# A change to a kernel

A Trainium2 kernel in Tile. Each change is traced through the code before it is run; then its result is given, and at the end why.

## The inputs

From the reference program:

~~~python
D_MODEL = 1024
BATCH = 1
SEQ = 512
DEPTH = 2
HEAD_DIM = 64
N_HEADS_A = D_MODEL // (2 * HEAD_DIM)
N_HEADS_B = D_MODEL // (2 * HEAD_DIM)
N_KV_B = N_HEADS_B // 4
N_HEADS_C = D_MODEL // HEAD_DIM
WINDOW_B = 128
DILATION_PAIRS = ((128, 1), (512, 4), (2048, 16))
BLOCK = 128
D_FF = 4 * D_MODEL
EPS = 1e-6
EVEN_IN_WIDTH = 3 * N_HEADS_A * HEAD_DIM + N_HEADS_B * HEAD_DIM + 2 * N_KV_B * HEAD_DIM
EVEN_MIX_WIDTH = (N_HEADS_A + N_HEADS_B) * HEAD_DIM
ODD_IN_WIDTH = 3 * N_HEADS_C * HEAD_DIM + N_HEADS_C
ODD_MIX_WIDTH = N_HEADS_C * HEAD_DIM
kernel_name = "hybrid_dilated_swa_sink_fox_sqrelu"
_drawn_inputs = setup_inputs
def setup_inputs(seed: int = 0) -> dict:
    key = jax.random.key(seed)
    ks = jax.random.split(key, 18)
    n_even = (DEPTH + 1) // 2
    n_odd = DEPTH // 2
    d = D_MODEL
    def nrm(k, shape, fan_in):
        return jax.random.normal(k, shape, jnp.float32) * fan_in ** -0.5
    def gain(k, shape):
        return 1.0 + 0.02 * jax.random.normal(k, shape, jnp.float32)
    return {
        "x": jax.random.normal(ks[0], (BATCH, SEQ, d), jnp.float32),
        "g_mix": gain(ks[1], (DEPTH, d)),
        "g_mlp": gain(ks[2], (DEPTH, d)),
        "w_in_even": nrm(ks[3], (n_even, d, EVEN_IN_WIDTH), d),
        "a_q_gain": gain(ks[4], (n_even, HEAD_DIM)),
        "a_k_gain": gain(ks[5], (n_even, HEAD_DIM)),
        "b_q_gain": gain(ks[6], (n_even, HEAD_DIM)),
        "b_k_gain": gain(ks[7], (n_even, HEAD_DIM)),
        "b_sinks": 0.5 * jax.random.normal(ks[8], (n_even, N_HEADS_B), jnp.float32),
        "w_out_even": nrm(ks[9], (n_even, EVEN_MIX_WIDTH, d), EVEN_MIX_WIDTH),
        "w_in_odd": nrm(ks[10], (n_odd, d, ODD_IN_WIDTH), d),
        "b_forget": jax.random.uniform(ks[11], (n_odd, N_HEADS_C), jnp.float32, 2.0, 6.0),
        "c_q_gain": gain(ks[12], (n_odd, HEAD_DIM)),
        "c_k_gain": gain(ks[13], (n_odd, HEAD_DIM)),
        "w_out_odd": nrm(ks[14], (n_odd, ODD_MIX_WIDTH, d), ODD_MIX_WIDTH),
        "w_up": nrm(ks[15], (DEPTH, d, D_FF), d),
        "w_down": nrm(ks[16], (DEPTH, D_FF, d), D_FF),
    }
def setup_inputs(seed=0):
    import zlib
    import numpy as np
    out = dict(_drawn_inputs(seed))
    spreads = {}
    factors = {'g_mix': 4.632,
     'a_q_gain': 8.0,
     'a_k_gain': 8.0,
     'b_q_gain': 8.0,
     'b_k_gain': 8.0,
     'c_q_gain': 8.0,
     'c_k_gain': 8.0,
     'b_sinks': 64.0}
    for name, (base, spread) in spreads.items():
        noise = np.random.default_rng([zlib.crc32(name.encode()), seed]).standard_normal(out[name].shape)
        drawn = base * np.exp(spread * noise) if base else spread * noise
        out[name] = __import__('jax').numpy.asarray(drawn.astype(out[name].dtype))
    for name, factor in factors.items():
        out[name] = (out[name] * factor).astype(out[name].dtype)
    return out
~~~

## The kernel

This version passes the check below. Parts that the changes do not touch are left out, as marked.

~~~python
from contextlib import ExitStack
import numpy as np
import concourse.bass as bass
import concourse.tile as tile
from concourse import mybir
from concourse.masks import make_identity
F32 = mybir.dt.float32
F32R = mybir.dt.float32r
BF16 = mybir.dt.bfloat16
I32 = mybir.dt.int32
AF = mybir.ActivationFunctionType
OP = mybir.AluOpType
AX = mybir.AxisListType
PSUM = bass.MemoryType.PSUM
P = 128
S = 512
D = 1024
DC = D // P
NT = S // P
FF = 4096
HD = 64
EPS = 1e-6
BIG = 1e30
HA = 8
HC = 16
RAW = 4
NHI = 7
NLO = 7
PAT_OP = (('pool', 'pool'), ('pool', 'dve'), ('pool', 'dve'), ('act', 'pool'))
SQ = (4, 4, 5, 5, 6, 6, 7, 7, 10)
R = 6
PAT_START = (('act', 'dve'), ('act', 'dve'))
WARM = 24
PSC = 'ggga'
GRAIN = 4
PRE = 0
STARTPIN = 4
JPIN = 1
PEPIN = True
XL = ((0, 0, 256), (0, 256, 512), (1, 0, 512), (1, 0, 0))
SQP = 5
SENG_W = 'vvvv'
FIN15 = (0, 0, 1, 3, 5)
REST = 11
UNP = True
LD1 = 6
PRE0 = 3
LS = 2
FIN = (0, 0, 1, 1, 2)
FIND = (0, 3, 7, 12, 17)
SCALE = (12, 14, 16, 18)
FIN12 = (0, 5)
RPL = 22
SC3 = (1, 3, 5, 7)
STATS = 3
PINS = 'pgva'
TENG = 'vvvv'
BANKS = {'pA': 4, 'pB': 4}
SKEW = 200
LAGS = (1, 1, 1)
PAT_MLP = (("act", "dve"),)
PAT_ATT = (('pool', 'dve'), ('pool', 'pool'))
YLO = 'dve'
SSQ = "vector"
def trunk(ctx, tc, x, g_mix, g_mlp, w_in_even, a_q_gain, a_k_gain, b_q_gain, b_k_gain, b_sinks,
# ... lines 66 to 68 left out
    consts = ctx.enter_context(tc.tile_pool(name="consts", bufs=1))
    small = ctx.enter_context(tc.tile_pool(name="small", bufs=2))
    act = ctx.enter_context(tc.tile_pool(name="act", bufs=14))
    wp = ctx.enter_context(tc.tile_pool(name="wp", bufs=3))
    ps = ctx.enter_context(tc.tile_pool(name="ps", bufs=1, space=PSUM))
    dram = ctx.enter_context(tc.tile_pool(name="dram", bufs=1, space=bass.MemoryType.DRAM))
    def bank(tag, name):
        return ps.tile([P, 512], F32, tag=tag, bufs=BANKS[tag], name=name)
    def slot(name):
        return act.tile([P, 2, 512], F32R, tag="act", name=name)
    def acc_slot(name):
        return act.tile([P, 2, 512], F32, tag="acc", bufs=4, name=name)
    ident = consts.tile([P, P], F32, name="ident")
    make_identity(nc, ident)
    identb = consts.tile([P, P], BF16, name="identb")
    nc.vector.tensor_copy(identb, ident)
    ones = consts.tile([P, P], F32, name="ones")
    nc.vector.memset(ones, 1.0)
    warm = consts.tile([P, 1], F32, name="warm")
    nc.scalar.activation(warm, ones[:, :1], AF.Exp)
    gcol = consts.tile([P, 40], F32, name="gcol")
    gg = consts.tile([P, 3], F32, name="gg")
    nsink = consts.tile([P, HA], F32, name="nsink")
    bfor = consts.tile([P, HC], F32, name="bfor")
    maskb = consts.tile([P, P], BF16, name="maskb")
# ... lines 94 to 96 left out
    xsp = dram.tile([DC // 2, P, 2, 512], F32, name="xsp")
    csp = dram.tile([HC, S], F32, name="csp")
    rcol = consts.tile([P, NT], F32, name="rcol")
    ecol = consts.tile([P, NT], F32, name="ecol")
    cnt = {"hi": 0, "start": STARTPIN}
    def rsqrt_small(dst, v):
        n = v.shape[2]
        y, t1 = (small.tile([P, NT * 8], F32, tag=f"rsq{i}", name="rsq")[:, :NT * n]
                 .rearrange("p (t h) -> p t h", h=n) for i in range(2))
        b = small.tile([P, NT * 8], I32, tag="rsqb", name="rsqb")[:, :NT * n].rearrange("p (t h) -> p t h", h=n)
        nc.vector.tensor_scalar(b, v.bitcast(I32), 1, None, op0=OP.logical_shift_right)
        nc.vector.tensor_scalar(y.bitcast(I32), b, -1.0, float(0x5f3759df), op0=OP.mult, op1=OP.add)
        for k in range(3):
            nc.vector.scalar_tensor_tensor(t1, v, -0.5, y, op0=OP.mult, op1=OP.mult)
            nc.vector.tensor_mul(t1, t1, y)
            nc.vector.scalar_tensor_tensor(dst if k == 2 else y, t1, 1.5, y, op0=OP.add, op1=OP.mult)
    def col_stats(ms):
        v = small.tile([P, NT], F32, tag="msv", name="msv")
        nc.vector.tensor_scalar(v, ms, 1.0 / D, EPS, op0=OP.mult, op1=OP.add)
        nc.vector.tensor_scalar_mul(ecol, v, EPS)
        rsqrt_small(rcol.unsqueeze(2), v.unsqueeze(2))
    def in_order(m):
        if cnt["start"]:
            tc.keep_in_program_order(m)
    def split(dst_h, dst_l, src, eng, lo="dve"):
        if eng == "act":
            in_order(nc.scalar.copy(dst_h, src))
        elif eng == "pool":
            nc.gpsimd.tensor_scalar(dst_h, src, 1.0, 1.0, op0=OP.mult, op1=OP.mult)
        else:
            nc.vector.tensor_copy(dst_h, src)
        in_order((nc.gpsimd if lo == "pool" else nc.vector).tensor_sub(dst_l, src, dst_h.bitcast(F32)))
    def scale_split(dst_h, dst_l, src, g):
        in_order(nc.scalar.activation(dst_h, src, AF.Copy, scale=g))
        in_order(nc.vector.scalar_tensor_tensor(dst_l, src, g, dst_h.bitcast(F32), op0=OP.mult, op1=OP.subtract))
    def mm3(o, wh, wl, xh, xl, start, stop, pin=False, more=False):
        m = nc.tensor.matmul(o, wh, xh, start=start, stop=False, skip_group_check=more)
        if pin:
            tc.keep_in_program_order(m)
        nc.tensor.matmul(o, wl, xh, start=False, stop=False, skip_group_check=more)
        nc.tensor.matmul(o, wh, xl, start=False, stop=stop, skip_group_check=more)
    def parts(src, eng):
        shape = list(src.shape)
        hi = wp.tile(shape, F32R, tag="whi", bufs=NHI, name="whi")
        lo = wp.tile(shape, F32R, tag="wlo", bufs=NLO, name="wlo")
        split(hi, lo, src, *eng)
        return hi, lo
    def load_w(srcs, w, kw, pat):
        raw = wp.tile([P, kw, w], F32, tag="wraw", bufs=RAW, name="wraw")
        for k, c, src in srcs:
            n, m = src.shape
            nc.sync.dma_start(raw[:, k:k + n // P, c:c + m], src.rearrange("(k p) c -> p k c", p=P))
        m = max(512 // w, 1)
        res = []
        for k in range(0, kw, m):
            cnt["hi"] += 1
            hi, lo = parts(raw[:, k:min(k + m, kw)], pat[cnt["hi"] % len(pat)])
            res += [(hi[:, j], lo[:, j]) for j in range(min(m, kw - k))]
        return res
    def layer_attention(li, hT, w_in, w_out, stats=None):
        with ExitStack() as c2:
            ap = c2.enter_context(tc.tile_pool(name=f"att{li}", bufs=1, reuse_waits="tile"))
            if li == 0:
                dist = ap.tile([P, 512], mybir.dt.float16, tag="dist", name="dist")
                lt = ap.tile([P, 512], F32, tag="lt", name="lt")
                lb = ap.tile([P, 256], BF16, tag="lb", name="lb")
            vset = [ap.tile([P, NT, 4, P], F32R, tag=f"v{i}", name=f"v{i}") for i in range(2)]
            p3 = ap.tile([P, 2, 512], F32R, tag="PT3", name="PT3")
            nc.gpsimd.memset(p3[:, :, 256:384].bitcast(F32), 0.0)
            def project(cols, use, pat=PAT_ATT, ahead=False):
                n = sum(b - a for a, b in cols)
                outs = [bank("pA", f"pj{t}") for t in range(NT)]
                pairs = 0
                kw = 4 if n == 256 else 2
                w = 1024 // kw if n <= 512 and n in (256, 512) else n
                for k0 in range(0, DC, kw):
                    srcs, o = [], 0
                    for a, b in cols:
                        srcs.append((0, o, w_in[k0 * P:(k0 + kw) * P, a:b]))
                        o += b - a
                    ws = load_w(srcs, w, kw, pat)
                    if ahead:
                        yield 0
                    last = k0 + kw == DC
                    for m in range(NT if last else kw):
                        for k, t in ([(k0 + kk, m) for kk in range(kw)] if last else [(k0 + m, t) for t in range(NT)]):
                            kk = k - k0
                            o = outs[t][:, :n]
                            ts = slice(t * P, (t + 1) * P)
                            xh, xl = hT[k][:, 0, ts], hT[k][:, 1, ts]
                            hi, lo = ws[kk]
                            nc.tensor.matmul(o, xh, hi[:, :n], start=k == 0, stop=False)
                            nc.tensor.matmul(o, xh, lo[:, :n], start=False, stop=False)
                            nc.tensor.matmul(o, xl, hi[:, :n], start=False, stop=k == DC - 1)
                            pairs += 1
                            if pairs % GRAIN == 0:
                                yield GRAIN / 32 * n
                use(outs)
                yield 0
            def norm_heads(outs, nh, sq_tag="sq", sq_bufs=1 + li):
                w = nh * HD
                qk = [ap.tile([P, 2, 512], F32, tag="qk", bufs=4, name="qk") for _ in range(2)]
                ss = small.tile([P, NT, 8], F32, tag="ss", name="ss")
                for t in range(NT):
                    q = qk[t // 2][:, t % 2, :w]
                    nc.scalar.copy(q, outs[t][:, :w])
                    sq = ap.tile([P, 512], F32, tag=sq_tag, bufs=sq_bufs, name="sq")
                    nc.scalar.activation(sq[:, :w], outs[t][:, :w], AF.Square)
                    nc.vector.reduce_sum(ss[:, t, :nh], sq[:, :w].rearrange("p (h d) -> p h d", d=HD), axis=AX.X)
                v = small.tile([P, NT, 8], F32, tag="ssv", name="ssv")
                nc.vector.scalar_tensor_tensor(v[:, :, :nh], ss[:, :, :nh], 1.0 / HD,
                                               ecol.unsqueeze(2).to_broadcast([P, NT, nh]), op0=OP.mult, op1=OP.add)
                rs = small.tile([P, NT, 8], F32, tag="rs", name="rs")
                rsqrt_small(rs[:, :, :nh], v[:, :, :nh])
                for t in range(NT):
                    q = qk[t // 2][:, t % 2, :w].rearrange("p (h d) -> p h d", d=HD)
                    nc.vector.tensor_mul(q, q, rs[:, t, :nh].unsqueeze(2).to_broadcast([P, nh, HD]))
                return qk
            def head_T(qk, off):
                pt = bank("pB", "qkT")
                for t in range(NT):
                    nc.tensor.transpose(pt[:, t * P:(t + 1) * P], qk[t // 2][:, t % 2, off:off + P], ident)
                return pt
            def prep_q(qk, off):
                pt = head_T(qk, off)
                both = act.tile([P, 2, 512], F32R, tag="acc", bufs=4, name="qs")
                nc.scalar.copy(both[:, 0], pt)
                nc.vector.tensor_sub(both[:, 1], pt, both[:, 0].bitcast(F32))
                q = ap.tile([P, 2, 512], F32R, tag="Q", bufs=2, name="Q")
                for h in range(2):
                    r = slice(h * HD, (h + 1) * HD)
                    r2 = slice((1 - h) * HD, (2 - h) * HD)
                    nc.sync.dma_start(q[r, h].bitcast(F32), both[r, 0].bitcast(F32))
                    nc.sync.dma_start(q[r2, h].bitcast(F32), both[r, 1].bitcast(F32))
                return q
            def prep_k(qk, off, g):
                pt = head_T(qk, off)
                both = act.tile([P, 2, 512], F32R, tag="acc", bufs=4, name="ks")
                scale_split(both[:, 0], both[:, 1], pt, g)
                ks = []
                for h in range(2):
                    k = ap.tile([P, 2, 512], F32R, tag="K", bufs=3, name="K")
                    r = slice(h * HD, (h + 1) * HD)
                    for r2 in (r, slice((1 - h) * HD, (2 - h) * HD)):
                        nc.sync.dma_start(k[r2].bitcast(F32), both[r].bitcast(F32))
                    ks.append(k)
                return ks
            def prep_v(outs, off, nh, i):
                V = vset[i % 2]
                for t in range(NT):
                    src = outs[t][:, off:off + nh * HD].rearrange("p (h d) -> p h d", d=HD)
                    scale_split(V[:, t, :nh, :HD], V[:, t, :nh, HD:], src, rcol[:, t:t + 1])
                return V
            def scores(q, k, j, kind, h, pr):
                bias = ap.tile([P, 512], F32, tag="bias", bufs=2, name="bias")
                if kind == "a":
                    nc.vector.scalar_tensor_tensor(bias, dist, -8.0 * float(slopes[HA + h]), lt, op0=OP.mult, op1=OP.add)
                elif kind == "b":
                    nc.vector.scalar_tensor_tensor(bias[:, :256], dist[:, 256:], -8.0 * float(slopes[h]), lb,
                                                   op0=OP.mult, op1=OP.add)
                else:
                    nc.sync.dma_start(bias, csp[h:h + 1, :].to_broadcast([P, S]))
                negm = small.tile([P, NT], F32, tag="negm", name="negm")
                den = small.tile([P, NT], F32, tag="den", name="den")
                rden = small.tile([P, NT], F32, tag="rden", name="rden")
                ps_ = []
                for i in range(NT):
                    qs = q[:, j, i * P:(i + 1) * P]
                    s = bank("pB", "S")
                    if kind == "b":
                        k0 = max(i - 1, 0) * P
                        n, nv = 256, (P if i == 0 else 256)
                    else:
                        k0 = 0
                        nv = (i + 1) * P
                        n = max(nv, 256)
                    nc.tensor.matmul(s[:, :n], qs, k[:, 0, k0:k0 + n], start=True, stop=False)
                    nc.tensor.matmul(s[:, :n], qs, k[:, 1, k0:k0 + n], start=False, stop=kind != "c")
                    if kind == "c":
                        nc.tensor.matmul(s[:, i * P:(i + 1) * P], identb, maskb, start=False, stop=True)
                        b = bias[:, :nv]
                    elif kind == "a":
                        b = bias[:, 384 - i * P:512]
                    else:
                        b = bias[:, 256 - nv:256]
                    p = ap.tile([P, (i + 1) * P + (4 if i < 2 else 0)], F32, tag=f"P{i}", bufs=2, name="P")
                    ne = nv
                    if kind == "b":
                        nc.gpsimd.tensor_copy(p[:, nv:nv + 1], nsink[:, h:h + 1])
                        ne = nv + 1
                    nc.vector.tensor_tensor_reduce(
                        out=p[:, :nv], in0=s[:, :nv], in1=b, op0=OP.add, op1=OP.min, scale=-0.125,
                        scalar=nsink[:, h:h + 1] if kind == "b" else 3e38, accum_out=negm[:, i:i + 1])
                    nc.scalar.activation(p[:, :ne], p[:, :ne], AF.Exp, scale=-1.0, bias=negm[:, i:i + 1],
                                         accum_out=den[:, i:i + 1])
                    pr.append(p)
                    ps_.append(p[:, :nv])
                    if i >= 2:
                        i0 = 0 if i == 2 else 3
                        nc.vector.reciprocal(rden[:, i0:i + 1], den[:, i0:i + 1])
                        for n in range(i0, i + 1):
                            if PSC[n] == "a":
                                nc.scalar.activation(ps_[n], ps_[n], AF.Copy, scale=rden[:, n:n + 1])
                            else:
                                nc.gpsimd.tensor_scalar(ps_[n], ps_[n], rden[:, n:n + 1], 1.0, op0=OP.mult, op1=OP.mult)
                    yield
            def values(pr, kind, V, vs, yf, j):
                pts = []
                for c in range(NT):
# ... lines 306 to 312 left out
                    if c < 2:
                        d = ap.tile([P, 2, 512 - c * P], F32R, tag=f"PT{c}", bufs=1, name="PT")
# ... lines 315 to 327 left out
                for n_, c in enumerate((0, 2, 1, 3) if kind == "b" else (0, 1, 2, 3)):
                    rhs, cols = pts[c]
                    for part in range(2):
                        nc.tensor.matmul(po[:, cols], V[:, c, vs], rhs[:, part], start=n_ == 0 and part == 0,
                                         stop=n_ == 3 and part == 1, skip_group_check=True)
                r = slice(j * HD, (j + 1) * HD)
                nc.scalar.copy(yf[r], po[HD:])
                nc.vector.tensor_add(yf[r], po[:HD], yf[r])
                yield
            ys = [None] * 8
            def head_values(prev):
                if prev is None:
                    return
                pr, kind, V, vs, yf, j, n = prev
                yield from values(pr, kind, V, vs, yf, j)
                if j:
                    y = slot(f"y{li}_{n}")
                    ys[n] = y
                    split(y[:, 0], y[:, 1], yf, "act", YLO)
            last_head = [None]
            pair = []
            def attend(get, koff, V, vslot, kind, h0, np_, y0, then=None):
                for p_ in range(np_):
                    q, kk = pair.pop(0) if pair else get(p_)
                    yf = ap.tile([P, 512], F32, tag="yf", bufs=1, name="yf")
                    yield
                    for j in range(2):
                        h = h0 + 2 * p_ + j
                        pr = []
                        old = head_values(last_head[0])
                        for i, _ in enumerate(scores(q, kk[j], j, kind, h, pr)):
                            yield
                            if j and i == PRE and p_ + 1 < np_:
                                pair.append(get(p_ + 1))
                            elif j and i == PRE and then is not None and then[0] in st:
                                pair.append(then[1](0))
                            if i >= LAGS["abc".index(kind)] and next(old, 0) is None:
                                yield
                        for _ in old:
                            yield
                        last_head[0] = (pr, kind, V(), vslot(2 * p_ + j), yf, j, y0 + p_)
            def last_values():
                for _ in head_values(last_head[0]):
                    yield
                last_head[0] = None
            def chain(*gens):
                for g in gens:
                    yield from g
            def run(att, dense, points):
                a = d = 0
                while att is not None:
                    (a0, d0), (a1, d1) = next((p, q) for p, q in zip(points, points[1:]) if a < q[0] or q is points[-1])
                    if dense is not None and d < d0 + (d1 - d0) * (a - a0) / (a1 - a0):
                        c = next(dense, None)
                        if c is None:
                            dense = None
                        else:
                            d += c
                    elif next(att, "end") == "end":
                        att = None
                    else:
                        a += 1
                if dense is not None:
                    for _ in dense:
                        pass
            accs = []
            def out_weights(pairs, c0):
                np_ = len(pairs)
                w = 1024 // np_
                runs, k = [], 0
                while k < np_:
                    m = k
                    while m + 1 < np_ and pairs[m + 1] == pairs[m] + 1:
                        m += 1
                    runs.append((k, 0, w_out[pairs[k] * P:(pairs[m] + 1) * P, c0 * P:c0 * P + w]))
                    k = m + 1
                return load_w(runs, w, np_, PAT_OP)
            def out_part(pairs, first, finish=None, tiles=None):
                np_ = len(pairs)
                w = 1024 // np_
                tiles = tiles or {}
                for c in range(DC):
                    c0, e = c // (w // P) * (w // P), c % (w // P)
                    if c0 not in tiles:
                        tiles[c0] = out_weights(pairs, c0)
                    ws = tiles[c0]
                    cw = slice(e * P, (e + 1) * P)
                    if first and c % 2 == 0:
                        xl = wp.tile([P, 2, 512], F32, tag="wraw", bufs=RAW, name="xl")
                        nc.sync.dma_start(xl, xsp[c // 2])
                        accs.append(acc_slot(f"acc{li}_{c // 2}"))
                    o = bank("pA", "op")
                    for kk, n in enumerate(pairs):
                        mm3(o, ws[kk][0][:, cw], ws[kk][1][:, cw], ys[n][:, 0], ys[n][:, 1], kk == 0, kk == np_ - 1)
                    a = accs[c // 2][:, c % 2]
                    nc.vector.tensor_add(a, o, xl[:, c % 2] if first else a)
                    if finish is not None:
                        finish(c, a)
                    yield 32 * np_
            tiles = {}
            st = {}
            def v_use(g, i):
                def use(outs):
                    st["v", g] = prep_v(outs, 0, 4, i)
                return use
            def qk_use(key, nh, *sq):
                def use(outs):
                    st["qk", key] = norm_heads(outs, nh, *sq)
                return use
            def all_of(gen):
                for _ in gen:
                    pass
            if li == 0:
                def qk_a(g):
                    return project([(g * 256, g * 256 + 256), (512 + g * 256, 512 + g * 256 + 256)], qk_use(g, 8),
                                   *((PAT_START, True) if g == 0 else ()))
                def v_a(g):
                    return project([(1024 + g * 256, 1024 + g * 256 + 256)], v_use(g, 0), PAT_START if g == 0 else PAT_ATT)
                def get_a(g, p_):
                    qk = st["qk", g]
                    return prep_q(qk, p_ * P), prep_k(qk, 256 + p_ * P, gg[:, 0:1])
                def att_a(g, then=None):
                    return attend(lambda p_: get_a(g, p_), 256, lambda: st["v", g], lambda j: j, "a", 4 * g, 2, 2 * g, then)
                def kv_b():
                    def use(outs):
                        st["v", 3] = prep_v(outs, P, 2, 1)
                        st["k", "b"] = norm_heads(outs, 2)
                    return project([(2048, 2304)], use, PAT_START)
                def get_b(p_):
                    if p_ == 0:
                        st["kb"] = prep_k(st["k", "b"], 0, gg[:, 1:2])
                    k = st["kb"][p_ // 2]
                    return prep_q(st["qk", "b"], p_ * P), [k, k]
                def att_b(then):
                    return attend(get_b, 0, lambda: st["v", 3], lambda j: j // 4, "b", 0, 4, 4, then)
                tables, first, qk0 = make_tables(ap, dist, lt, lb), start(ap, hT), qk_a(0)
                next(tables)
                for i, n in enumerate((1, 1 + 8 // GRAIN, 1 + 8 // GRAIN, 1 + 8 // GRAIN)):
                    cnt["start"] = i < STARTPIN
                    next(first)
                    for _ in range(n):
                        next(qk0)
                    if i == 0:
                        next(tables)
                cnt["start"] = False
                for _ in range(8 // GRAIN):
                    next(qk0)
                next(first)
                all_of(qk0)
                all_of(v_a(0))
                run(chain(att_a(0, (("qk", "b"), get_b)), att_b((("qk", 1), lambda p_: get_a(1, p_))), att_a(1), last_values()),
                    chain(kv_b(), project([(1536, 2048)], qk_use("b", 8)), qk_a(1), v_a(1),
                          out_part([0, 1, 4, 5], True), out_part([6, 7], False)),
                    [(0, SKEW / 2), (33, 768 + SKEW), (109, 1536 + SKEW), (152, 2930)])
                last = [2, 3]
            else:
                def qk_c(g):
                    return project([(g * 256, g * 256 + 256), (1024 + g * 256, 1024 + g * 256 + 256)], qk_use(g, 8))
                def v_c(g):
                    return project([(2048 + g * 256, 2048 + g * 256 + 256)], v_use(g, g))
                def vf_c():
                    def use(outs):
                        forget(ap, outs)
                        v_use(0, 0)(outs)
                    return project([(2048, 2304), (3072, 3088)], use, PAT_START)
                def get_c(g, p_):
                    qk = st["qk", g]
                    return prep_q(qk, p_ * P), prep_k(qk, 256 + p_ * P, gg[:, 2:3])
                def att_c(g):
                    return attend(lambda p_: get_c(g, p_), 256, lambda: st["v", g], lambda j: j, "c", 4 * g, 2, 2 * g,
                                  (("qk", g + 1), lambda p_: get_c(g + 1, p_)) if g < 3 else None)
                g = vf_c()
                for _ in range(STATS):
                    next(g)
                stats()
                all_of(g)
                all_of(qk_c(0))
                run(chain(*[att_c(g) for g in range(4)], last_values()),
                    chain(*[f(g) for g in range(1, 4) for f in (qk_c, v_c)],
                          out_part([0, 1, 2, 3], True), out_part([4, 5], False)),
                    [(0, SKEW / 2), (33, 768 + SKEW), (71, 1536 + SKEW), (109, 2304 + SKEW), (152, 3700)])
                last = [6, 7]
            def finish(f):
                all_of(out_part(last, False, f, tiles))
            return accs, finish
    def squares(c, a, ssum, pool, on_pool=0):
        if c == 0:
            nc.scalar.activation(ssum, a, AF.Square)
        else:
            sq = pool.tile([P, 512], F32, tag="b", bufs=2, name="sqx")
            nc.scalar.activation(sq, a, AF.Square)
            (nc.gpsimd if c < on_pool else nc.vector).tensor_add(ssum, ssum, sq)
    def token_sums(ssum, pin=False):
        pc = bank("pB", "pc")
        for t in range(NT):
            m = nc.tensor.matmul(pc[:, t:t + 1], ssum[:, t * P:(t + 1) * P], ones[:, :1], start=True, stop=True)
            if pin:
                tc.keep_in_program_order(m)
        return pc[:, :NT]
    def start(ap, hT):
        xt = [acc_slot(f"x{i}") for i in range(4)]
        def load_x(half, a, b):
            for i in range(2):
                nc.sync.dma_start(xt[2 * half + i][:, :, a:b],
                                  x[0, i * 256:(i + 1) * 256, half * 512 + a:half * 512 + b]
                                  .rearrange("(t p) d -> p t d", p=P))
        def gains(rows, n, o):
            pg = bank("pA", "pg")
            nc.tensor.transpose(pg[:, :n], rows[:n, :], ident[:n, :n])
            in_order(nc.vector.tensor_copy(gcol[:, o:o + n], pg[:, :n]))
        def chunk(c):
# ... lines 539 to 547 left out
            def spill():
                if c % 2 == 0:
                    xs.append(ap.tile([P, 2, 512], F32, tag="qk", bufs=4, name="xs"))
                nc.scalar.copy(xs[-1][:, c % 2], pt)
                if c % 2:
                    nc.gpsimd.dma_start(xsp[c // 2], xs[-1])
            return spill
        w = bank("pA", "warm")
        for _ in range(WARM):
            nc.tensor.matmul(w[:, :P], identb, identb, start=True, stop=True)
        xs, todo = [], []
        ms = small.tile([P, 2, NT], F32, tag="ms0", name="ms0")
        rows = ap.tile([P, P], F32, tag="P0", bufs=2, name="rows")
        nc.sync.dma_start(rows[:16], g_mix.rearrange("l (c p) -> (l c) p", p=P))
        for pair, (half, a, b) in enumerate(XL):
# ... lines 563 to 572 left out
            if pair % 2:
                half = pair // 2
                for t in range(NT):
                    junk = ap.tile([P, 512], F32, tag="sq", bufs=1, name="junk")
# ... lines 577 to 580 left out
        rows = ap.tile([P, P], F32, tag="P0", bufs=2, name="rows")
# ... lines 582 to 585 left out
        sink = small.tile([P, HA], F32, tag="sink", name="sink")
# ... lines 587 to 594 left out
    def make_tables(ap, dist, lt, lb):
        def scratch(dt, tag, name):
            return ap.tile([P, 512], dt, tag=tag, bufs=2, name=name)
# ... lines 598 to 620 left out
    def forget(ap, outs):
        z = ap.tile([P, NT, HC], F32, tag="fz", name="fz")
# ... lines 623 to 628 left out
        e = ap.tile([HC, S], F32, tag="bias", bufs=2, name="fe")
# ... lines 630 to 632 left out
        lf = ap.tile([HC, S], F32, tag="bias", bufs=2, name="lf")
        nc.vector.scalar_tensor_tensor(lf, pz[:HC], 0.0, e, op0=OP.min, op1=OP.subtract)
        nc.vector.tensor_scalar_mul(lf, lf, -8.0)
        one = ap.tile([HC, S], F32, tag="sq", bufs=2, name="one")
        nc.vector.memset(one, 1.0)
        cc = ap.tile([HC, S], F32, tag="yf", bufs=1, name="cc")
        nc.vector.tensor_tensor_scan(cc, one, lf, 0.0, op0=OP.mult, op1=OP.add)
        nc.scalar.dma_start(csp, cc)
    def mlp(li, accs, attention_end, last):
        with ExitStack() as c2:
            mp = c2.enter_context(tc.tile_pool(name=f"mlp{li}", bufs=1, reuse_waits="tile"))
            ssum = consts.tile([P, 512], F32, tag="ssum", name="ssum")
            xin = mp.tile([P, 2, DC, 512], F32R, tag="xin", name="xin")
            pinned = [False]
            def pin(flag, m):
                if flag in PINS and (pinned[0] or not UNP):
                    tc.keep_in_program_order(m)
            def vec(m):
                pin("v", m)
            def sca(m):
                pin("a", m)
            def pool(m):
                pin("g", m)
            late = []
            def halves(dst_h, dst_l, src):
                sca(nc.scalar.copy(dst_h, src))
                late.append(lambda: vec(nc.vector.tensor_sub(dst_l, src, dst_h.bitcast(F32))))
            def catch_up():
                fs = list(late)
                late.clear()
                for f in fs:
                    f()
            def finish(c, a):
                scale_split(xin[:, 0, c], xin[:, 1, c], a, gcol[:, 16 + 8 * li + c:17 + 8 * li + c])
                if c == LD1:
                    load(1)
                catch_up()
            def t_sums(b, t):
                b11, b12, b21, b22 = (b[:, i // 2, i % 2 * 256:i % 2 * 256 + 256] for i in range(4))
                t1, t3, t2, t4 = (t[:, i // 2, i % 2 * 256:i % 2 * 256 + 256] for i in range(4))
                for e, (o, x, y) in zip(TENG, ((t1, b12, b11), (t3, b22, b12), (t2, b22, t1), (t4, b21, t2))):
                    if e == "v":
                        vec(nc.vector.tensor_sub(o, x, y))
                    else:
                        pool(nc.gpsimd.tensor_sub(o, x, y))
            def mean_squares():
                if last:
                    vec(nc.vector.tensor_scalar(r2col, token_sums(ssum, True), 1.0 / D, EPS, op0=OP.mult, op1=OP.add))
                    vec(nc.vector.reciprocal(r2col, r2col))
                    return
                pr = bank("pB", "r2")
                tc.keep_in_program_order(nc.tensor.matmul(pr, ones, ssum, start=True, stop=True))
                vec(nc.vector.tensor_scalar(ssum, pr, 1.0 / D, EPS, op0=OP.mult, op1=OP.add))
            def scale(a, eng="g"):
                if eng == "v":
                    vec(nc.vector.tensor_mul(a, a, ssum))
                else:
                    pool(nc.gpsimd.tensor_mul(a, a, ssum))
            def scale_residual(dp, eng="gg"):
                for e in range(2):
                    scale(accs[dp][:, e], eng[e])
            r2col = small.tile([P, NT], F32, tag="r2col", name="r2col")
# ... lines 695 to 708 left out
            NP = len(pos)
            raws, sums, ready, res, store = {}, {}, {}, {}, {}
            wd = w_down[li].rearrange("(u e p) c -> e p u c", e=2, p=P)
            def load(j):
                if j in raws or j >= len(items) or items[j][0] == "T":
                    return
                it = items[j]
                raws[j] = [wp.tile([P, 4, 256], F32, tag="wraw", bufs=RAW, name="wraw") for _ in range(2)]
                for h in range(2):
                    if it[0] != "U":
                        src = wd[h, :, 4 * it[1]:4 * it[1] + 4, it[2] * 256:it[2] * 256 + 256]
                    else:
                        src = w_up[li, h * 512:(h + 1) * 512, it[1] * 256:it[1] * 256 + 256].rearrange(
                            "(k p) c -> p k c", p=P)
                    nc.sync.dma_start(raws[j][h], src)
            LOADS = {-2: 11, -1: 21, 0: 22, 6: 12, 16: 220}
            def load_t(n):
                for j, it in enumerate(items):
# ... lines 727 to 730 left out
                    for kp in range(2):
                        if q in (11, 12, 220):
                            r = wp.tile([P, 2, 512], F32, tag="wraw", bufs=RAW, name="wraw")
                        else:
                            r = mp.tile([P, 2, 512], F32, tag="mraw", bufs=4, name="mraw")
# ... lines 736 to 753 left out
            def quarter(j, q):
                return raws[j][q % 10 - 1][:, :, (q // 10 - 1) * P:(q // 10) * P]
            def ws(j, i):
# ... lines 757 to 760 left out
                s = sums[j, i] = mp.tile([P, 4, P], F32, tag=f"s{i}", bufs=1, name="s")
# ... lines 762 to 769 left out
            ORDER = ((11, "b11", "X"), (1, "t1", "Z"), (2, "t2", "Y"), (4, "b22", "Z"), (3, "t3", "Y"), (12, "b21", "X"),
                     (22, "t4", "Y"))
            def early(n):
                if n < NP:
                    j, p = pos[n]
                    load(j)
                    load_t(n)
                    if items[j][0] == "D" and ORDER[p][0] < 10:
                        ws(j, ORDER[p][0])
            def prep(n):
# ... lines 780 to 782 left out
                if items[j][0] == "T":
                    i = {1: 22, 2: 22, 3: 21, 4: 22, 22: 220}.get(ORDER[p // 4][0], ORDER[p // 4][0])
                    hi = wp.tile([P, 512], F32R, tag="whi", bufs=NHI, name="whi")
                    lo = wp.tile([P, 512], F32R, tag="wlo", bufs=NLO, name="wlo")
# ... lines 787 to 794 left out
                hi = wp.tile([P, 4, P], F32R, tag="whi", bufs=NHI, name="whi")
                lo = wp.tile([P, 4, P], F32R, tag="wlo", bufs=NLO, name="wlo")
                halves(hi, lo, src)
                ready[n] = hi, lo
            def up(j, p, hi, lo):
                if p % 2 == 0:
                    res[j, p] = bank(("pA", "pB")[items[j][1] % 2 if last else j % 2], "up")
                o = res[j, p - p % 2]
                for k in range(4):
                    x = xin[:, :, 4 * (p % 2) + k]
                    mm3(o, hi[:, k], lo[:, k], x[:, 0], x[:, 1], p % 2 == 0 and k == 0, bool(p % 2 and k == 3),
                        "p" in PINS and k == 0 and pinned[0])
            def up_end(j, p):
                if p == 0:
                    res[j] = mp.tile([P, 2, 512], F32, tag="u", bufs=2, name="u")
                if p % 2:
                    sca(nc.scalar.activation(res[j][:, p // 2], res[j, p - 1], AF.Relu))
            def direct(j, p, hi, lo):
                if p % 2 == 0:
                    res[j, p] = bank(("pA", "pB")[j % 2], "dn")
                o = res[j, p - p % 2]
                for k in range(4):
                    v = store[12 + k, p % 2]
                    mm3(o, hi[:, k], lo[:, k], v[:, 0], v[:, 1], p % 2 == 0 and k == 0, bool(p % 2 and k == 3), k == 0)
            def direct_end(j, p):
# ... lines 820 to 824 left out
                if c == 0:
                    res["ssum2"] = consts.tile([P, 512], F32, tag="ssum", name="ssum2")
# ... lines 827 to 863 left out
                def block(b, k, hi, lo):
                    s = store[4 * items[j][1] + k][name]
                    o = res[j, bk][b]
                    sh, sl = (s(part)[:, b * P:(b + 1) * P] for part in range(2))
                    m = nc.tensor.matmul(o, sh, hi, start=new and k == 0, stop=False, skip_group_check=not new)
                    pin("p", m)
                    nc.tensor.matmul(o, sh, lo, start=False, stop=False, skip_group_check=not new)
                    nc.tensor.matmul(o, sl, hi, start=False, stop=k == 3, skip_group_check=not new)
# ... lines 872 to 896 left out
            def rest_T(n):
                e, t, b = n // 4, n // 2 % 2, n % 2
                if b == 0:
                    pool_, tag, bufs = {(0, 0): (act, "act", 14), (0, 1): (mp, "rest", 1)}.get((e, t), (act, "acc", 4))
                    rest[e, t] = pool_.tile([P, 2, 512], F32, tag=tag, bufs=bufs, name="rest")
                m = 2 * t + b
                pt = bank("pB", "rT")
                for c in range(4):
                    pin("p", nc.tensor.transpose(pt[:, c * P:(c + 1) * P],
                                                 accs[2 * e + c // 2][:, c % 2, m * P:(m + 1) * P], ident))
                sca(nc.scalar.copy(rest[e, t][:, b], pt))
            def mm_half(o, wh, wl, b, start, stop, pin_, more):
                m = nc.tensor.matmul(o, wh, b(0), start=start, stop=False, skip_group_check=more)
                if pin_:
                    pin("p", m)
                nc.tensor.matmul(o, wl, b(0), start=False, stop=False, skip_group_check=more)
                nc.tensor.matmul(o, wh, b(1), start=False, stop=stop, skip_group_check=more)
            def combine(j, p):
                i, _, bk = ORDER[p]
                o = res[j, bk]
                a = accs[items[j][2]]
                if i == 11:
                    sca(nc.scalar.copy(res[j, "Y"], o))
                else:
                    e, t = {2: (0, 1), 1: (1, 1), 3: (1, 1), 12: (0, 0), 22: (1, 0), 4: (0, 1)}[i]
                    x = a[:, e, t * 256:t * 256 + 256]
                    vec(nc.vector.tensor_add(x, o, x))
            def unit_end(j):
                u = items[j][1]
                v = res[j]
                def square():
                    for e in range(2):
                        sca(nc.scalar.activation(v[:, e], v[:, e], AF.Square))
                def whole(e):
                    s = slot("s") if u < 15 else mp.tile([P, 2, 512], F32R, tag="t24", bufs=2, name="s")
                    halves(s[:, 0], s[:, 1], v[:, e])
                    store[u, e] = s
                def part(e):
                    sca(nc.scalar.activation(v[:, e], v[:, e], AF.Square))
                    scale(v[:, e], "v")
                    whole(e)
                    if u == 15:
                        catch_up()
                if not last and u >= 12:
                    return [lambda: part(0), lambda: part(1)]
                def tsum():
                    t = res[j, "t"] = mp.tile([P, 2, 512], F32, tag="t", bufs=1, name="t")
                    t_sums(v, t)
                def b_part():
                    s = mp.tile([P, 2, 256], F32R, tag="b11", bufs=5, name="b11")
                    halves(s[:, 0], s[:, 1], v[:, 0, :256])
                    s2 = slot("b2")
                    halves(s2[:, 0], s2[:, 1], v[:, 1])
                    store[u] = {"b11": lambda part: s[:, part], "b21": lambda part: s2[:, part, :256],
                                "b22": lambda part: s2[:, part, 256:]}
                def t_part(i):
                    if i and u % 4 == 0 and u:
                        s = mp.tile([P, 2, 512], F32R, tag="t24", bufs=2, name="t24")
                    else:
                        s = slot("t13" if i == 0 else "t24")
                    halves(s[:, 0], s[:, 1], res[j, "t"][:, i])
                    for n, o in ((("t1", 0), ("t3", 256)), (("t2", 0), ("t4", 256)))[i]:
                        store[u][n] = lambda part, o=o: s[:, part, o:o + 256]
# ... lines 960 to 963 left out
            def at(n, f):
                todo.setdefault(n, []).append(f)
            def plan(j):
                if items[j][0] != "U":
                    return
                u = items[j][1]
                n0 = first[j + 1]
                if not last and u >= 12:
                    offs = FIN12 if u == 12 else (0, 1)
                else:
                    offs = FIN15 if u == 15 else FIND if u % 4 == 0 and u else FIN
                for i, f in enumerate(unit_end(j)):
                    at(n0 + offs[i], f)
            class sq_pool:
                @staticmethod
                def tile(shape, dt, tag=None, bufs=None, name=None):
                    return mp.tile([P, 512], F32, tag="sq", bufs=2, name=name)
# ... lines 981 to 986 left out
            else:
# ... lines 988 to 990 left out
                at(RPL, lambda: vec(nc.vector.reciprocal(ssum, ssum)))
            def end(n):
                if n < 0:
                    return
                j, p = pos[n]
                {"U": up_end, "D": combine, "E": direct_end, "T": combine_t}[items[j][0]](j, p)
                if not last and items[j] == ("U", 15):
                    if p % 2:
                        unit_end(j)[p // 2]()
                elif n + 1 == NP or pos[n + 1][0] != j:
                    plan(j)
# ... lines 1002 to 1034 left out
    accs, end = layer_attention(0, [], w_in_even[0], w_out_even[0])
    hT, stats = mlp(0, accs, end, False)
    accs, end = layer_attention(1, hT, w_in_odd[0], w_out_odd[0], stats)
    mlp(1, accs, end, True)
_INS = ["x", "g_mix", "g_mlp", "w_in_even", "a_q_gain", "a_k_gain", "b_q_gain", "b_k_gain", "b_sinks",
        "w_out_even", "w_in_odd", "b_forget", "c_q_gain", "c_k_gain", "w_out_odd", "w_up", "w_down"]
def kernel(**inputs):
# ... lines 1042 to 1045 left out
    for name in _INS:
        a = np.ascontiguousarray(inputs[name])
        arrays[f"in_{name}"] = a
        args.append(nc.dram_tensor(f"in_{name}", a.shape, mybir.dt.from_np(a.dtype), kind="ExternalInput").ap())
    o = nc.dram_tensor("out_0", (1, S, D), F32, kind="ExternalOutput").ap()
# ... lines 1051 to 1056 left out
~~~

## The check

Each version is built for the chip and then run in the instruction-level simulator with its race detector on. The run must end, and the outputs must be finite and agree with the reference within bounds. A version can fail by a data race, a semaphore race, a deadlock, NaN or inf, wrong values, a read of memory that it has not written, or a refusal by the build. The simulator fills memory that was never written with NaN and refuses most reads of bytes that still belong to an earlier tile. Tile gives a tile its slot at its first write; tiles of one tag take their slots in the order in which the code first writes them, while other ready work may be reordered; a deadlock over slots is found when the kernel is built.

## Change 1, to the kernel above

~~~diff
--- before.py
+++ after.py
@@ -1,4 +1,4 @@
-from contextlib import ExitStack
+from contextlib import ExitStack, contextmanager
 import numpy as np
 import concourse.bass as bass
 import concourse.tile as tile
@@ -34,6 +34,8 @@
 PSC = 'ggga'
 GRAIN = 4
 PRE = 0
+LATER = 0
+LATER_PAIR = 0
 STARTPIN = 4
 JPIN = 1
 PEPIN = True
@@ -56,7 +58,7 @@
 PINS = 'pgva'
 TENG = 'vvvv'
 BANKS = {'pA': 4, 'pB': 4}
-SKEW = 200
+SKEW = 300
 LAGS = (1, 1, 1)
 PAT_MLP = (("act", "dve"),)
 PAT_ATT = (('pool', 'dve'), ('pool', 'pool'))
@@ -98,6 +100,11 @@
     csp = dram.tile([HC, S], F32, name="csp")
     rcol = consts.tile([P, NT], F32, name="rcol")
     ecol = consts.tile([P, NT], F32, name="ecol")
+    @contextmanager
+    def later(n):
+        tc.cur_priority += n
+        yield
+        tc.cur_priority -= n
     cnt = {"hi": 0, "start": STARTPIN}
     def rsqrt_small(dst, v):
         n = v.shape[2]
@@ -193,24 +200,30 @@
                                 yield GRAIN / 32 * n
                 use(outs)
                 yield 0
-            def norm_heads(outs, nh, sq_tag="sq", sq_bufs=1 + li):
+            def norm_heads(outs, nh):
                 w = nh * HD
-                qk = [ap.tile([P, 2, 512], F32, tag="qk", bufs=4, name="qk") for _ in range(2)]
+                if nh > 2:
+                    qk = [ap.tile([P, 2, 512], F32, tag="qk", bufs=4, name="qk") for _ in range(2)]
+                else:
+                    qk = act.tile([P, 2, 512], F32, tag="acc", bufs=4, name="kb")
+                    qk = [qk[:, i].rearrange("p (t c) -> p t c", t=2) for i in range(2)]
                 ss = small.tile([P, NT, 8], F32, tag="ss", name="ss")
                 for t in range(NT):
-                    q = qk[t // 2][:, t % 2, :w]
-                    nc.scalar.copy(q, outs[t][:, :w])
-                    sq = ap.tile([P, 512], F32, tag=sq_tag, bufs=sq_bufs, name="sq")
-                    nc.scalar.activation(sq[:, :w], outs[t][:, :w], AF.Square)
-                    nc.vector.reduce_sum(ss[:, t, :nh], sq[:, :w].rearrange("p (h d) -> p h d", d=HD), axis=AX.X)
-                v = small.tile([P, NT, 8], F32, tag="ssv", name="ssv")
-                nc.vector.scalar_tensor_tensor(v[:, :, :nh], ss[:, :, :nh], 1.0 / HD,
-                                               ecol.unsqueeze(2).to_broadcast([P, NT, nh]), op0=OP.mult, op1=OP.add)
-                rs = small.tile([P, NT, 8], F32, tag="rs", name="rs")
-                rsqrt_small(rs[:, :, :nh], v[:, :, :nh])
-                for t in range(NT):
-                    q = qk[t // 2][:, t % 2, :w].rearrange("p (h d) -> p h d", d=HD)
-                    nc.vector.tensor_mul(q, q, rs[:, t, :nh].unsqueeze(2).to_broadcast([P, nh, HD]))
+                    nc.scalar.copy(qk[t // 2][:, t % 2, :w], outs[t][:, :w])
+                with later(LATER):
+                    for t in range(NT):
+                        q = qk[t // 2][:, t % 2, :w]
+                        sq = ap.tile([P, 512], F32, tag="sq", bufs=1 + li, name="sq")
+                        nc.scalar.activation(sq[:, :w], q, AF.Square)
+                        nc.vector.reduce_sum(ss[:, t, :nh], sq[:, :w].rearrange("p (h d) -> p h d", d=HD), axis=AX.X)
+                    v = small.tile([P, NT, 8], F32, tag="ssv", name="ssv")
+                    nc.vector.scalar_tensor_tensor(v[:, :, :nh], ss[:, :, :nh], 1.0 / HD,
+                                                   ecol.unsqueeze(2).to_broadcast([P, NT, nh]), op0=OP.mult, op1=OP.add)
+                    rs = small.tile([P, NT, 8], F32, tag="rs", name="rs")
+                    rsqrt_small(rs[:, :, :nh], v[:, :, :nh])
+                    for t in range(NT):
+                        q = qk[t // 2][:, t % 2, :w].rearrange("p (h d) -> p h d", d=HD)
+                        nc.vector.tensor_mul(q, q, rs[:, t, :nh].unsqueeze(2).to_broadcast([P, nh, HD]))
                 return qk
             def head_T(qk, off):
                 pt = bank("pB", "qkT")
@@ -358,9 +371,11 @@
                         for i, _ in enumerate(scores(q, kk[j], j, kind, h, pr)):
                             yield
                             if j and i == PRE and p_ + 1 < np_:
-                                pair.append(get(p_ + 1))
+                                with later(LATER_PAIR):
+                                    pair.append(get(p_ + 1))
                             elif j and i == PRE and then is not None and then[0] in st:
-                                pair.append(then[1](0))
+                                with later(LATER_PAIR):
+                                    pair.append(then[1](0))
                             if i >= LAGS["abc".index(kind)] and next(old, 0) is None:
                                 yield
                         for _ in old:
@@ -378,12 +393,13 @@
                 while att is not None:
                     (a0, d0), (a1, d1) = next((p, q) for p, q in zip(points, points[1:]) if a < q[0] or q is points[-1])
                     if dense is not None and d < d0 + (d1 - d0) * (a - a0) / (a1 - a0):
-                        c = next(dense, None)
-                        if c is None:
+                        c = next(dense, "end")
+                        if c == "end":
                             dense = None
-                        else:
+                        elif c is not None:
                             d += c
-                    elif next(att, "end") == "end":
+                            continue
+                    if next(att, "end") == "end":
                         att = None
                     else:
                         a += 1
@@ -406,6 +422,8 @@
                 np_ = len(pairs)
                 w = 1024 // np_
                 tiles = tiles or {}
+                while any(ys[n] is None for n in pairs):
+                    yield None
                 for c in range(DC):
                     c0, e = c // (w // P) * (w // P), c % (w // P)
                     if c0 not in tiles:
@@ -423,7 +441,7 @@
                     nc.vector.tensor_add(a, o, xl[:, c % 2] if first else a)
                     if finish is not None:
                         finish(c, a)
-                    yield 32 * np_
+                    yield 16 * np_
             tiles = {}
             st = {}
             def v_use(g, i):
@@ -478,7 +496,7 @@
                 run(chain(att_a(0, (("qk", "b"), get_b)), att_b((("qk", 1), lambda p_: get_a(1, p_))), att_a(1), last_values()),
                     chain(kv_b(), project([(1536, 2048)], qk_use("b", 8)), qk_a(1), v_a(1),
                           out_part([0, 1, 4, 5], True), out_part([6, 7], False)),
-                    [(0, SKEW / 2), (33, 768 + SKEW), (109, 1536 + SKEW), (152, 2930)])
+                    [(0, SKEW), (33, 768 + SKEW), (109, 1536 + SKEW), (152, 2304)])
                 last = [2, 3]
             else:
                 def qk_c(g):
@@ -505,7 +523,7 @@
                 run(chain(*[att_c(g) for g in range(4)], last_values()),
                     chain(*[f(g) for g in range(1, 4) for f in (qk_c, v_c)],
                           out_part([0, 1, 2, 3], True), out_part([4, 5], False)),
-                    [(0, SKEW / 2), (33, 768 + SKEW), (71, 1536 + SKEW), (109, 2304 + SKEW), (152, 3700)])
+                    [(0, SKEW), (33, 768 + SKEW), (71, 1536 + SKEW), (109, 2304 + SKEW), (152, 3072)])
                 last = [6, 7]
             def finish(f):
                 all_of(out_part(last, False, f, tiles))
~~~

### Trace

1. The diff, hunk by hunk.
 - Imports `contextmanager`; adds `LATER = 0`, `LATER_PAIR = 0`; `SKEW` goes from 200 to 300.
 - Adds `later(n)`, which shifts `tc.cur_priority` by n.
 - `norm_heads`: with `nh == 2` the result goes to one tile of tag "acc" (bufs 4) instead of two of tag "qk". All four copies out of PSUM come first, and the squares read the SBUF copy. Tag "sq" keeps 1 + li buffers.
 - `attend`: prefetches are wrapped in `later(0)`.
 - `run`: a dense step that yields None lets attention advance.
 - `out_part`: yields None until its `ys` exist; each chunk now counts `16 * np_` instead of `32 * np_`.
 - Pacing points of both layers: last targets 2304 and 3072 instead of 2930 and 3700, first ones `SKEW` instead of `SKEW / 2`.

2. `later(0)`. Adding and subtracting 0 changes nothing, and the generator yields once, as a context manager needs. No `yield` of `attend` sits inside the block. Nothing moves here.

3. `norm_heads` with nh = 2. `kb` is [P, 2, 512] F32; `kb[:, i]` has 512 columns, split as (t 2, c 256). `qk[t // 2][:, t % 2, :128]` is written for t = 0..3, and `head_T(qk, 0)` reads exactly columns 0:128 of each. Every byte read is written. Squaring `q` is safe because the in-place `tensor_mul` follows it in program order and Tile tracks the dependence. After the copies out of PSUM, ScalarE and VectorE only see SBUF operands there.

4. Does `kb` starve tag "acc"? It lives from the use of `kv_b` (d = 256) until `prep_k(st["k", "b"], ...)` in `get_b(0)`. Meanwhile `prep_q` and `prep_k` take short-lived `qs` and `ks` from the other three slots. At `get_b(0)`, `kb`, `qs` and `ks` make three. It fits.

5. The long-lived users of tag "acc" are the accumulators: `accs.append(acc_slot(...))` at c = 0, 2, 4, 6 of the first `out_part`. They are added to by `out_part([6, 7])` and `out_part([2, 3])` and then read in `mlp`, so none is released during attention. Once all four are first written, no `qs` or `ks` can follow. The question is whether acc3 now precedes the last `get`.

6. Counting attention steps. Each pair yields 1, each head 4 for `scores` plus the yields of the previous head's `values`, called v. Part of `values` is left out. The printed points fix v: `att_b` spans 109 − 33 = 76 = 4 + 8(4 + v), so v = 5. Then `att_a(0)` is 1 + 4 + 9 + 1 + 9 + 9 = 33, and `att_a(1)` plus the final values is 38 + 5 = 43, reaching 152. All three agree.

7. The last prefetch of layer 0. `att_a(1)` starts at a = 109; its first yield gives 110, head 0 gives 119, the first score yield of head 1 gives 120. The next call has `j and i == PRE and p_ + 1 < np_` true and runs `get_a(1, 1)`, hence `prep_q` and `prep_k`. It is traced at a = 120.

8. Dense work. `project` has 32 pairs and yields 8 times GRAIN/32·n, so n units: 256 + 512 + 512 + 256 = 1536 before `out_part`. Before the change, chunks cost 128, and c = 6 ran only from d = 1536 + 768 = 2304. The target at a = 120 was 1736 + 1194·11/43 ≈ 2041, so acc3 came after the last prefetch.

9. After the change, chunks cost 64. The target passes 1536 at a = 80 (1068 + 47·10.1 ≈ 1543). The gate asks for `ys[5]`, which is set while the head after pair 1 of `att_b` finishes: 33 + 38 + 1 + 9 = 81, on the call after it. So chunk 0 is traced at a = 82 (target 1563). Chunk 2 (acc1) starts at d = 1664, a = 92. Chunk 4 (acc2) starts at d = 1792, a = 105. Chunk 6 starts at d = 1920: at a = 117 the target is 1836 + 468·8/43 ≈ 1923, above 1920, so it runs and acc3 is traced.

10. Does the gate hold chunk 6 back? `while any(ys[n] is None for n in pairs)` is tested only on entry and for pairs 0, 1, 4, 5. It was passed at a = 82. Nothing in `out_part` asks whether attention still needs slots of this tag.

11. Consequence at a = 120. In code order the "acc" tag sees acc0, acc1, acc2, acc3, then `qs` for pair 1 of `att_a(1)`. Tiles of one tag are first written in code order, so `nc.scalar.copy(both[:, 0], pt)` needs a fifth slot. A slot comes free only after the last accessor of an accumulator. Those include `out_part([2, 3])`, which reads `ys[3]`, produced by the very pair waiting on `qs`. The wait is circular, and no priority breaks it, since acc3 must get its slot first.

12. Earlier prefetches for comparison: `get_b(3)` is at a = 82, with at most one accumulator; `get_a(1, 0)` at a = 101 sees two. Both fit. Only the one at 120 meets four.

13. Layer 1 repeats it. Dense work is 3·768 = 2304, chunk 6 starts at 2304 + 384 = 2688, and at a = 117 the target is 2604 + 468·8/43 ≈ 2691. `att_c(3)` also starts at 109 with its last prefetch at 120. The same cycle would form.

14. V buffers under the larger skew. `v_c(2)` overwrites `vset[0]` at d = 1536, a ≈ 57; the last value reads of `att_c(0)` end near a = 43. `v_c(3)` comes at a ≈ 95 against 81 for `att_c(1)`. `v_a(1)` comes at about 80 against 43. The order in code is right, so no stale value arises.

15. Tag "qk" with 4 buffers: `qk_a(1)` allocates at d = 1280, a ≈ 54, when the tiles of `qk_a(0)` had their last read at about a = 14. The "b" pair and the new pair fill four. This closes, and `run` itself ends, since a None from dense always leads to an attention step.

16. Weighing. The only fault found is over slots of tag "acc": the halved chunk cost brings acc3 to a = 117, three steps before the last `qs`/`ks`. The flatter last targets, 468 units over 43 steps, do not hold it back enough. It does not depend on the schedule, and would show when the kernel is built. The remaining doubt is the count v = 5, which rests on the pacing constants rather than on the unseen lines of `values`. A deadlock is forecast.

Verdict before the run: it deadlocks (chance of passing: 10 in 100).

### Result

The version deadlocked.

~~~text
DeadlockException: Deadlock detected!
Tile qs_2496 (needed by I-2497, InstTensorCopy from kernel.py::236) is waiting for a slot of tag 'acc' of pool 'act' (bufs=4); all of that tag's slots are held by acc0_0_2023, acc0_1_2150, acc0_2_2323, acc0_3_2447.
Tile wraw_2997 (needed by I-2999, InstDMACopy from kernel.py::741) is waiting for a slot of tag 'wraw' (without tag= or offset=, a tile's tag is its name) of pool 'wp' (bufs=4); all of that tag's slots are held by wraw_2865, wraw_2970, wraw_2971, wraw_2996.
If the tiles on a line above must be live at the same time, raise bufs= for their tag or give some of them another tag.
  line 1069, in kernel: with tile.TileContext(nc) as tc:
~~~

## Trying a fix

Step 11 found this fault: `qs_2496` waits on tag 'acc' (bufs=4) behind `acc0_0_2023`, `acc0_1_2150`, `acc0_2_2323` and `acc0_3_2447`. One repair is to hold chunk 6 until the last `get` is traced; gating on that event also covers step 13. The `wraw_2997` line is likely downstream.

~~~diff
--- before.py
+++ after.py
@@ -363,4 +363,5 @@
                 for p_ in range(np_):
                     q, kk = pair.pop(0) if pair else get(p_)
+                    st["fetched"] = then is None and p_ + 1 == np_
                     yf = ap.tile([P, 512], F32, tag="yf", bufs=1, name="yf")
                     yield
@@ -426,4 +427,6 @@
                     yield None
                 for c in range(DC):
+                    while first and c == 6 and not st.get("fetched"):
+                        yield None
                     c0, e = c // (w // P) * (w // P), c % (w // P)
                     if c0 not in tiles:
~~~

Only the last `attend` of each layer has `then` None, so `fetched` turns true once its second pair is in hand. `acc3` then follows every `qs` and `ks`, and None lets attention advance. The new risk is that three accumulators leave one slot: `ks` must wait for the DMAs that read `qs`. Those need Q slots released by earlier scores, so no cycle appears. A second, hidden fault remains possible but less likely. Chance of passing: 83 in 100.

The patched version passed the check.

The run confirms that holding chunk 6 removes the cycle, in both layers of the one build; the patched version was not run on a chip. The patch cures the fault. It orders slightly more than needed: `fetched` is set at a = 128, eight steps after the last prefetch is called for, so in layer 0 chunk 6, due at a = 117, waits until `fetched` is set, and chunk 7 waits behind it; both are still traced before attention ends. The new costs and `SKEW` stay. No run tested either layer's gate alone.

## Why change 1 failed

The deciding rule comes from the check's description: tiles of one tag are first written in the order in which the code writes them, so once accumulators written earlier in code hold all four slots of the tag, a later `qs` must wait for the last use of one of them, and here that last use comes after `out_part([2, 3])`, which itself needs that `qs`. Before the change nothing but pacing protected these lines: with chunks of 128, the fourth accumulator came at d = 2304, well past the target at the last prefetch. The gate replaces that margin with an explicit order.

On a chip. The build stops while the instructions are being ordered, so no program exists and nothing reaches a chip.

The trace in hindsight. Steps 9 to 11 decided it, and the run bears them out. Step 15 is wrong at "last read at about a = 14": `get_a(0, 1)` runs after 1 + 4 + 1 = 6 attention steps; its conclusion stands. The count v = 5 in step 6 was inferred from the pacing points, since part of `values` is left out; the result fits it. Step 13 names the same fault in layer 1. The failing build stopped on layer 0 tiles, so that one was never shown by itself. The patched version lacks both, because its gate waits for the last pair of each layer and does not depend on v or on the points.

To carry over. When a change alters the cost or the pacing points that interleave two streams of code, recount at which step each long-lived tile of a shared tag is first written, and check that at every short-lived request, up to the last, the tag's `bufs` still leave it a slot.
